# A change to a kernel

A Trainium2 kernel in raw Bass. Each change is traced through the code before it is run; then its result is given, and at the end why.

## The inputs

From the reference program:

~~~python
D_MODEL = 1024
BATCH = 1
SEQ = 512
DEPTH = 2
HEAD_DIM = 64
QBLOCK = 128
N_A = 8
N_B = 8
N_B_KV = 2
WINDOW = 128
N_C = 8
N_IDX = 8
D_IDX = 32
TOPK_MAX = 256
N_D = 8
Q_LORA = 256
KV_LORA = 128
QK_NOPE = 64
QK_ROPE = 32
V_DIM = 64
ROPE_THETA = 10000.0
REL_BUCKETS = 32
REL_MAX_EXACT = 16
REL_MAX_DIST = 128
REL_SLOTS = N_B + N_C
D_FF = 4 * D_MODEL
EPS = 1e-6
EVEN_SIZES = (N_A * HEAD_DIM, N_A * HEAD_DIM, N_A * HEAD_DIM, N_A,
              N_B * HEAD_DIM, N_B_KV * HEAD_DIM, N_B_KV * HEAD_DIM)
EVEN_IN = sum(EVEN_SIZES)
EVEN_OUT = N_A * HEAD_DIM + N_B * HEAD_DIM
ODD_SIZES = (N_C * HEAD_DIM, HEAD_DIM, HEAD_DIM,
             N_IDX * D_IDX, D_IDX, N_IDX,
             Q_LORA, KV_LORA, QK_ROPE)
ODD_IN = sum(ODD_SIZES)
ODD_OUT = N_C * HEAD_DIM + N_D * V_DIM
kernel_name = "hybrid_fox_swa_dsa_mla_trunk"
_drawn_inputs = setup_inputs
def setup_inputs(seed: int = 0) -> dict:
    key = jax.random.key(seed)
    ks = jax.random.split(key, 20)
    NE = (DEPTH + 1) // 2
    NO = DEPTH // 2
    f32 = jnp.float32
    def nrm(k, shape, fan_in):
        return jax.random.normal(k, shape, f32) * (fan_in ** -0.5)
    def gain(k, shape):
        return 1.0 + 0.02 * jax.random.normal(k, shape, f32)
    return {
        "x": jax.random.normal(ks[0], (BATCH, SEQ, D_MODEL), f32),
        "norm_mix_e": gain(ks[1], (NE, D_MODEL)),
        "w_in_e": nrm(ks[2], (NE, D_MODEL, EVEN_IN), D_MODEL),
        "b_forget": 2.0 + 0.5 * jax.random.normal(ks[3], (NE, N_A), f32),
        "sink_logits": 0.5 * jax.random.normal(ks[4], (NE, N_B), f32),
        "w_out_e": nrm(ks[5], (NE, EVEN_OUT, D_MODEL), EVEN_OUT),
        "norm_mix_o": gain(ks[6], (NO, D_MODEL)),
        "w_in_o": nrm(ks[7], (NO, D_MODEL, ODD_IN), D_MODEL),
        "norm_cq": gain(ks[8], (NO, Q_LORA)),
        "norm_ckv": gain(ks[9], (NO, KV_LORA)),
        "w_uq": nrm(ks[10], (NO, Q_LORA, N_D * (QK_NOPE + QK_ROPE)), Q_LORA),
        "w_ukv": nrm(ks[11], (NO, KV_LORA, N_D * (QK_NOPE + V_DIM)), KV_LORA),
        "w_out_o": nrm(ks[12], (NO, ODD_OUT, D_MODEL), ODD_OUT),
        "norm_mlp": gain(ks[13], (DEPTH, D_MODEL)),
        "w_mlp1": nrm(ks[14], (DEPTH, D_MODEL, D_FF), D_MODEL),
        "w_mlp2": nrm(ks[15], (DEPTH, D_FF, D_MODEL), D_FF),
        "rel_bias": 0.5 * jax.random.normal(ks[16], (REL_BUCKETS, REL_SLOTS), f32),
        "norm_final": gain(ks[17], (D_MODEL,)),
    }
def setup_inputs(seed=0):
    import zlib
    import numpy as np
    out = dict(_drawn_inputs(seed))
    spreads = {}
    factors = {'norm_mix_e': 4.436,
     'sink_logits': 8.0,
     'norm_mix_o': 5.97,
     'norm_cq': 8.0,
     'norm_ckv': 8.0,
     'norm_final': 2.868}
    for name, (base, spread) in spreads.items():
        noise = np.random.default_rng([zlib.crc32(name.encode()), seed]).standard_normal(out[name].shape)
        drawn = base * np.exp(spread * noise) if base else spread * noise
        out[name] = __import__('jax').numpy.asarray(drawn.astype(out[name].dtype))
    for name, factor in factors.items():
        out[name] = (out[name] * factor).astype(out[name].dtype)
    return out
~~~

## The kernel

This version passes the check below. Parts that the changes do not touch are left out, as marked.

~~~python
from contextlib import ExitStack
import numpy as np
import concourse.bass as bass
from concourse import mybir
F32 = mybir.dt.float32
F32R = mybir.dt.float32r
BF16 = mybir.dt.bfloat16
ALU = mybir.AluOpType
ACT = mybir.ActivationFunctionType
AX = mybir.AxisListType
P = 128
D = 1024
KT = D // P
S = 512
NQ = S // P
# ... lines 16 to 20 left out
HD = 64
NH = 8
# ... lines 23 to 33 left out
def shape_constants():
# ... lines 35 to 54 left out
    rope = np.zeros((P, S), np.float32)
    rope[0:64] = 1
    rope[64:96] = np.concatenate([cos, cos])
    rope[96:128] = np.concatenate([-sin, sin])
    causal = np.where(np.arange(P)[None, :] <= np.arange(P)[:, None], 0, NEG).astype(np.float32)
    fixed = np.concatenate([ident, hot, ident[::-1], causal], axis=1)
    return {"c_onehot": onehot, "c_fixed": np.ascontiguousarray(fixed), "c_rope": rope}
# ... lines 62 to 67 left out
def slab_plan():
    even = [("fa", 1536)] + [(f"ka{i}", 512 + P * i) for i in range(4)] + [(f"qa{i}", P * i) for i in range(4)] \
        + [(f"va{i}", 1024 + P * i) for i in range(4)] + [("kb", 2056), ("vb", 2184)] \
        + [(f"qb{i}", 1544 + P * i) for i in range(4)]
    odd = [("nar", 896), ("qi0", 640), ("qi1", 768), ("cq0", 936), ("cq1", 1064), ("ckv", 1192), ("kv", 512)] \
        + [(f"qc{i}", P * i) for i in range(4)]
    return even, odd
# ... lines 75 to 80 stand in the diff
N_MLP1 = N_OUT1 + KT
N_END = N_MLP1 + 2 * KT * GROUPS
NAR = N_IN1
GAIN = {"mix_e": 0, "mlp0": 8, "mix_o": 16, "mlp1": 24, "final": 32, "cq": 40, "ckv": 42}
N_GAIN = 43
def trunk(nc, x, norm_mix_e, w_in_e, b_forget, sink_logits, w_out_e, norm_mix_o, w_in_o, norm_cq, norm_ckv,
          w_uq, w_ukv, w_out_o, norm_mlp, w_mlp1, w_mlp2, rel_bias, norm_final,
          c_onehot, c_fixed, c_rope, out):
    with ExitStack() as ctx:
        def sb(name, shape, dt=F32):
            return ctx.enter_context(nc.sbuf_tensor(name, shape, dt))
        def sem(name):
            return ctx.enter_context(nc.semaphore(name))
        bank = [ctx.enter_context(nc.psum_tensor(f"bank{i}", [P, 512], F32)) for i in range(8)]
        bias_rows = nc.dram_tensor("bias_rows", (2 * NH, 1024), F32, kind="Internal").ap()
        xT = sb("xT", [P, KT, S])
        xh = sb("xh", [P, KT, S], F32R)
        xl = sb("xl", [P, KT, S], F32R)
# ... lines 99 to 102 left out
        rstd_q = sb("rstd_q", [P, S])
# ... lines 104 to 110 left out
        strip_raw = sb("strip_raw", [P, 2, S])
        strip_h = sb("strip_h", [P, 2, S], F32R)
        strip_l = sb("strip_l", [P, 2, S], F32R)
        rope = sb("rope", [P, S])
# ... lines 115 to 150 left out
        qb = (xh[:, 4:8, :], xl[:, 4:8, :])
# ... lines 152 to 165 left out
        qc = (xh[:, 0:4, :], xl[:, 0:4, :])
# ... lines 167 to 175 left out
        x_tok = [(praw[:, 0:512], praw[:, 512:1024]), (praw[:, 1024:1536], praw[:, 1536:2048]),
                 (tbuf_flat[:, 0:512], tbuf_flat[:, 512:1024]), (sqsum[:, :], rstd[:, :])]
# ... lines 178 to 183 stand in the diff
        g_rows = rstd_q[0:N_GAIN, 0:P]
        table = rstd_k[0:BUCKETS + 1, 2 * P:2 * P + 2 * NH]
        w_scaled = rstd_q[0:N_IDX, :]
# ... lines 187 to 204 left out
        slab_taken = sem("slab_taken")
        p_hi = sem("p_hi")
        p_lo = sem("p_lo")
# ... lines 208 to 225 left out
        scores_ready = sem("scores_ready")
        max_ready = sem("max_ready")
# ... lines 228 to 235 stand in the diff
        pt_lo = sem("pt_lo")
        o_ready = sem("o_ready")
        o_hi = sem("o_hi")
        o_lo = sem("o_lo")
        strip_loaded = [sem("strip_loaded0"), sem("strip_loaded1")]
        sink_set = sem("sink_set")
# ... lines 242 to 282 left out
        def weights_of(n):
            def block(w, col, width=P, row=0, rows=D):
                return w[row:row + rows, col:col + width].rearrange("(k p) n -> p k n", p=P)
            if n < N_OUT0:
                name, col = EVEN[n]
# ... lines 288 to 316 left out
        def out_tile(j):
            h = j % NH
            return {"A": 0, "B": 4, "C": 0, "D": 4}[attention(j)] + h // 2, 64 * (h % 2)
# ... lines 320 to 327 left out
        def out_bank(j):
            return bank[6] if j < 2 * NH else bank[7]
# ... lines 330 to 339 left out
        def low_pieces():
# ... lines 341 to 343 left out
            for k in range(2):
                src, dst = columns(uq_raw[:, k, :], 96), [columns(wuq[a][:, k, :], P) for a in range(2)]
# ... lines 346 to 352 left out
        def _(sp):
            def load_slab(n, src=None):
                if n >= 2:
                    sp.wait_ge(w_hi, n - 1)
                    sp.wait_ge(w_lo, n - 1)
# ... lines 358 to 364 left out
                src = weights_of(n)
                width = src.shape[2]
                dst = raw[:, n % 2, 0:KT * width].rearrange("p (k n) -> p k n", k=KT)
                sp.dma_start(dst, src).then_inc(raw_loaded[n % 2], 16)
            def load_mlp_group(layer, n0, g):
# ... lines 370 to 372 left out
                for s in range(2 * KT):
                    sp.wait_ge(w_hi, base + (s - 1))
                    sp.wait_ge(w_lo, base + (s - 1))
                    slot = (n0 + s) % 2
                    dst = raw[:, slot, :].rearrange("p (k n) -> p k n", k=KT)
                    if s < KT:
                        src = w1[:, :, bass.ds(g * D + P * s, P)]
                    else:
                        src = w2[:, bass.ds(g, 1), :, P * (s - KT):P * (s - KT + 1)]
                        dst = raw[:, slot, :].rearrange("p (o k n) -> p o k n", k=KT, o=1)
                    sp.dma_start(dst, src).then_inc(raw_loaded[slot], 16)
            def load_mlp(layer, n0):
                with sp.Fori(0, GROUPS) as g:
                    load_mlp_group(layer, n0, g)
            def load_strip(j):
                slot = j % 2
                if attention(j - 2) in "BC":
                    sp.wait_ge(prep_ready, prep_rank(j - 2) + 1)
# ... lines 391 to 394 left out
                src = bias_rows[row:row + 1, off:off + width + P - 1]
                src = bass.AP(src.tensor, src.offset, [[1, P], [1, width]])
                sp.dma_start(strip_raw[:, slot, c0:c0 + width], src).then_inc(strip_loaded[slot], 16)
            for a in range(3):
                sp.dma_start((praw[:, 0:1024], praw[:, 1024:2048], tbuf_flat)[a], x[0, P * a:P * (a + 1), :])\
                    .then_inc(x_loaded[a], 16)
            for half in range(2):
                sp.dma_start(x_tok[3][half], x[0, 3 * P:4 * P, 512 * half:512 * (half + 1)]).then_inc(x_loaded[3], 16)
            for key, src in (("mix_e", norm_mix_e[0]), ("mlp0", norm_mlp[0]), ("mix_o", norm_mix_o[0]),
                             ("mlp1", norm_mlp[1]), ("final", norm_final), ("cq", norm_cq[0]), ("ckv", norm_ckv[0])):
                rows = src.shape[0] // P
                sp.dma_start(g_rows[GAIN[key]:GAIN[key] + rows, :], src.rearrange("(t p) -> t p", p=P))\
# ... lines 407 to 409 left out
            for dst, src in ((rstd_k[:, 0:2 * P], c_fixed[:, P + NH:3 * P + NH]), (table[0:BUCKETS, :], rel_bias),
                             (onehot, c_onehot), (rope[:, :], c_rope), (bfor[:, :], b_forget.rearrange("a h -> h a")),
                             (sink_in[:, :], sink_logits.to_broadcast([P, NH]))):
                sp.dma_start(dst, src).then_inc(setup_loaded, 16)
            for n in range(2, 8):
                load_slab(n)
            sp.wait_ge(bias_copied, 1)
            sp.dma_start(bias_rows, bias_out).then_inc(bias_stored, 16)
# ... lines 418 to 424 stand in the diff
            sp.dma_start(uq_raw, w_uq[0].rearrange("(k p) n -> p k n", p=P)).then_inc(low_loaded, 16)
            sp.dma_start(ukv_raw, w_ukv[0]).then_inc(low_loaded, 16)
            for n in range(N_OUT0 + 4, N_MLP0):
                load_slab(n)
# ... lines 429 to 435 stand in the diff
                load_slab(n)
            load_mlp(1, N_MLP1)
            for a in range(NQ):
                sp.wait_ge(fin_v, a + 1)
                sp.wait_ge(fin_a, a + 1)
                sp.dma_start(out[0, P * a:P * (a + 1), :], otok[:, a % 2, :]).then_inc(out_stored[a % 2], 16)
            for a in range(2):
                sp.wait_ge(out_stored[a], 32)
        @block.tensor
        def _(pe):
# ... lines 446 to 463 left out
            def slab_tiles(n, ks, whole):
                pe.wait_ge(w_hi, n + 1)
                pe.wait_ge(w_lo, n + 1)
                for k in ks:
                    cols = slice(P * k, P * (k + 1))
                    last = product(pj(n)[:, :], (wh[:, n % 2, cols], wl[:, n % 2, cols]), (xh[:, k, :], xl[:, k, :]),
# ... lines 470 to 484 left out
            def turn_values(n, b):
                pe.wait_ge(slab_taken, n + 1)
# ... lines 487 to 490 left out
            def mlp_group(n0, H0, norm, g):
                base = n0 + 16 * g
                for s in range(2 * KT):
                    n = base + s
                    pe.wait_ge(slab_taken, n - 3)
# ... lines 496 to 506 left out
            def scores(j):
                kind, h, slot = attention(j), j % NH, j % 2
                r = 64 * (h % 2)
                if kind in "ABC":
                    pe.wait_ge(prep_ready, prep_rank(j) + 1)
# ... lines 512 to 521 stand in the diff
                for i, (blk, b, col, width, _) in enumerate(units(j)):
                    if i == 0 or units(j)[i - 1][1] != b:
                        if j not in (0, 2 * NH):
# ... lines 525 to 527 left out
                    if kind == "B":
# ... lines 529 to 542 left out
                        last = product(dst[:, 2:width], (qb[0][r:r + 64, t, qs], qb[1][r:r + 64, t, qs]),
                                       (kb[0][r:r + 64, kv, ks], kb[1][r:r + 64, kv, ks]), start=False)
                    else:
# ... lines 546 to 552 left out
                        elif kind == "D":
# ... lines 554 to 556 left out
                        else:
# ... lines 558 to 564 left out
                            last = product(dst, (qc[0][r:r + 64, t, qs], qc[1][r:r + 64, t, qs]),
# ... lines 566 to 568 left out
            def turn_probs(j):
                slot = j % 2
                if j == 0:
                    pe.wait_ge(slab_taken, N_OUT0)
                if j == 2 * NH:
                    pe.wait_ge(slab_taken, N_OUT1)
# ... lines 575 to 579 left out
                for i, (kt, b, col, q0, nq) in enumerate(parts):
                    if (i == 0 or parts[i - 1][1] != b):
                        before = [x for x in range(j) if x // (2 * NH) == j // (2 * NH) and any(bb == b for bb, _ in pt_banks(x))]
                        if before:
                            x = before[-1]
                            k = [bb for bb, _ in pt_banks(x)].index(b)
                            pe.wait_ge(pt_lo, pt_before(x) + k + 1)
                    for q in range(q0, q0 + nq, P):
                        blk = q // P
                        _, _, _, width, pcol = unit_of(j, blk)
# ... lines 590 to 597 left out
                            done = nc.tensor.transpose(dst, probs[:, slot, c:c + P], ident[:, :])
                    if i + 1 == len(parts) or parts[i + 1][1] != b:
                        done.then_inc(pt_ready, 1)
# ... lines 601 to 607 stand in the diff
                    pc = PT_COL[b] + col
                    t = h // 2
                    v = {"A": lambda a: va[a][:, kt, P * t:P * (t + 1)],
# ... lines 611 to 613 left out
                    last = product(out_bank(j)[:, q0:q0 + nq], (v(0), v(1)),
                                   (probT_h[:, pc:pc + nq], probT_l[:, pc:pc + nq]),
                                   start=i == 0, stop=i == 3, check=kind != "B")
# ... lines 617 to 623 stand in the diff
                if h == 2:
                    pe.wait_ge(slab_taken, N_OUT1)
                for k in range(2):
# ... lines 627 to 630 left out
            def latent_key(h):
# ... lines 632 to 635 left out
                product(latent_banks(h)[1][0:64, :], (wuk[0][:, HD * h:HD * (h + 1)], wuk[1][:, HD * h:HD * (h + 1)]),
                        ckv).then_inc(dq_ready, 1)
            def heads(first, last, steps):
                for s in steps:
                    if first <= s + 2 < last:
                        scores(s + 2)
                    if latent(first, s + 4):
                        latent_query((s + 4) % NH)
                    if first <= s:
                        values(s)
                    if first <= s + 1 < last:
                        turn_probs(s + 1)
                    if latent(first, s + 4):
# ... lines 649 to 662 stand in the diff
                    if n >= n0 + 4:
                        pe.wait_ge(slab_taken, n - 3)
                    slab_tiles(n, order, order)
# ... lines 666 to 683 left out
            for n in range(N_OUT0):
                name = EVEN[n][0]
# ... lines 686 to 692 stand in the diff
                if n == 1:
                    pe.wait_ge(memsets_done, 1)
                if n == 4:
                    bias_products()
                if EVEN[n][0] == "va1":
                    pe.wait_ge(bias_copied, 1)
                part = {1: lambda: sum_squares("mix_e"), 2: lambda: spread("mix_e")}.get(n)
                slab(n, n % 2, dst, (xh, xl), (lambda k: pe.wait_ge(xg_lo, k + 1)) if n == 0 else None, width,
                     part, KT - 1 if n == 1 else 5)
                prev = EVEN[n - 1][0] if n else ""
                if prev in ("va0", "va1", "va2", "va3", "vb"):
                    v = [e[0] for e in EVEN if e[0][0] == "v"].index(prev)
                    if v >= 2:
                        pe.wait_ge(p_lo, n - 2)
                    turn_values(n - 1, 1 + v % 2)
            heads(0, 2 * NH, steps0[2:-1])
            out_projection(N_OUT0, 0, 16)
            mlp(N_MLP0, 0, "mlp0")
            def input_slab(i, norm_part=None, after=KT - 1):
                n = N_IN1 + i
                pe.wait_ge(slab_taken, n - 3)
                slab(n, n % 2, pj(n)[:, :], (xh, xl), (lambda k: pe.wait_ge(xg_lo, 2 * KT + k + 1)) if i == 0 else None,
# ... lines 715 to 719 left out
            pe.wait_ge(wi_scaled, 1)
            for a in range(NQ):
# ... lines 722 to 728 stand in the diff
                    if i:
                        pe.wait_ge(relu_ready, 3 * (i - 1) + blk)
# ... lines 731 to 734 left out
                n = N_IN1 + 4 + i // 4
                if i % 4 == 0:
                    pe.wait_ge(slab_taken, n - 3)
# ... lines 738 to 744 stand in the diff
                ts = slice(P * a, P * (a + 1))
                product(bank[1 + a % 2][:, :], (ckv[0][:, ts], ckv[1][:, ts]), wuv).then_inc(dv_ready, 1)
# ... lines 747 to 752 left out
            turn_values(N_IN1 + 6, 3)
# ... lines 754 to 761 left out
            out_projection(N_OUT1, 16, 32)
            mlp(N_MLP1, KT * GROUPS, "mlp1")
            pe.wait_ge(slab_taken, N_END)
# ... lines 765 to 776 left out
        def _(act):
            def copy(dst, src, scale=1.0):
                return nc.scalar.activation(dst, src, ACT.Copy, scale=scale)
            def split(slot, loaded, free, width=P):
# ... lines 781 to 783 left out
                copy(wh[:, slot, 0:KT * width], raw[:, slot, 0:KT * width]).then_inc(w_hi, 1)
# ... lines 785 to 787 left out
            def square(norm, m, src, wait=None):
# ... lines 789 to 798 left out
                nc.scalar.activation(dst, src, ACT.Square).then_inc(sq_ready, 1)
# ... lines 800 to 802 left out
            def normed_hi(norm, m):
                copy(normed(norm)[0][:, m, :], xT[:, m, :], gain[:, GAIN[norm] + m:GAIN[norm] + m + 1]).then_inc(xg_hi, 1)
            def projected(p, name, n):
# ... lines 806 to 820 left out
                act.wait_ge(slab_taken, n + 1)
# ... lines 822 to 828 left out
                elif name == "nar":
                    copy(w_scaled, t[32:32 + N_IDX, :], float(N_IDX ** -0.5)).then_inc(wi_scaled, 1)
# ... lines 831 to 841 left out
                elif name[0:2] == "cq" or name == "ckv":
# ... lines 843 to 846 left out
                    copy(cq[0][:, m, :] if norm == "cq" else ckv[0], t, gain[:, g:g + 1]).then_inc(p_hi, 1)
                else:
                    i = int(name[2])
                    dst = {"ka": ka, "qa": qa, "qb": qb, "qc": qc, "qi": qi}[name[0:2]][0][:, i, :]
                    src = {"qb": qb_raw, "qc": qc_raw}.get(name[0:2])
                    copy(dst, src[i] if src else t).then_inc(p_hi, 1)
            def forget_gate(p):
# ... lines 854 to 860 left out
                copy(fl[0:NH, :], rstd_q[0:NH, :]).then_inc(p_hi, 1)
            def hidden(n, slot, H):
                act.wait_ge(h32, H + 1)
                copy(hid[0][:, slot, :], sq[:, slot % 2, :]).then_inc(h_hi, 1)
            def mlp_group(n0, H0, g, norm=None, low=False):
                for s in range(2 * KT):
# ... lines 867 to 872 left out
                    elif norm:
                        m = s - KT
                        square(norm, m, xT[:, m, :], (slab_taken, n + 1))
                        if norm == "final":
                            copy(xT[:, m, :], xT[:, m, :], gain[:, GAIN[norm] + m:GAIN[norm] + m + 1]).then_inc(xg_hi, 1)
                        else:
                            normed_hi(norm, m)
                        if low:
                            if m == 0:
                                act.wait_ge(low_loaded, 32)
                            src, dst = low_pieces()[m]
                            copy(dst[0], src).then_inc(low_hi, 1)
# ... lines 885 to 889 left out
            def strip(j):
# ... lines 891 to 897 left out
                copy(strip_h[:, slot, 0:width], strip_raw[:, slot, 0:width]).then_inc(strip_hi_ready, 1)
            def factors_of_sums(j):
# ... lines 900 to 903 left out
                for blk, _, _, _, _ in units(j):
                    copy(diag[slot][:, P * blk:P * (blk + 1)], ident, rsum[:, slot, blk:blk + 1]).then_inc(diag_made, 1)
            def heads(first, last, steps):
                for s in steps:
                    if first <= s + 3 < last and attention(s + 3) in "BC":
                        strip(s + 3)
                    if latent(first, s + 1):
                        factors_of_sums(s + 1)
                    if first <= s:
                        for k, (b, w) in enumerate(pt_banks(s)):
# ... lines 914 to 916 left out
                            copy(probT_h[:, PT_COL[b]:PT_COL[b] + w], bank[b][:, 0:w]).then_inc(pt_hi, 1)
                    if latent(first, s + 3):
# ... lines 919 to 928 stand in the diff
                        if j >= 2:
                            act.wait_ge(pt_ready, pt_before(j - 1))
# ... lines 931 to 936 left out
                            if i + 1 == len(us) or us[i + 1][1] != b:
                                e.then_inc(exp_done, 1)
# ... lines 939 to 944 stand in the diff
                        act.wait_ge(dq_t, h + 1)
                        copy(qd[0][0:96, slot, :], tbuf[0:96, 0, :]).then_inc(dq_hi, 1)
            def out_projection(n0, norm):
                for m in range(KT):
# ... lines 949 to 951 left out
                    square(norm, m, xT[:, m, :], (slab_taken, n + 1))
                    normed_hi(norm, m)
            act.dma_start(fixed[:, :], c_fixed[:, 0:P + NH]).then_inc(fixed_loaded, 16)
            def x_part(a):
                act.wait_ge(x_turned, 2 * a + 1)
                copy(xT[:, 0:4, P * a:P * (a + 1)],
# ... lines 958 to 964 left out
            copy(gain[:, :], bank[0][:, 0:N_GAIN]).then_inc(setup_act, 1)
# ... lines 966 to 977 left out
            copy(sinks[:, :, 0], sink_in[:, :])
            copy(ident_b[:, :], ident)
            copy(flip_r[:, :], rstd_k[:, 0:P])
            copy(causal[:, :], rstd_k[:, P:2 * P])
# ... lines 982 to 984 left out
            projected(0, "fa", 0)
            projected(1, EVEN[1][0], 1)
            projected(2, EVEN[2][0], 2)
            act.wait_ge(bias_made, 1)
            for c in range(2):
                last = copy(bias_out[:, 512 * c:512 * (c + 1)], bank[1 + c][0:2 * NH, :])
            last.then_inc(bias_copied, 1)
            steps = head_steps(0, 2 * NH)
            for n in range(4, N_OUT0):
                if n == N_OUT0 - 1:
                    heads(0, 2 * NH, steps[:2])
                split_slab(n + 2)
# ... lines 997 to 1008 stand in the diff
            projected(p0, "nar", N_IN1)
            projected(p0 + 1, "qi0", N_IN1 + 1)
            split_slab(N_IN1 + 4)
            projected(p0 + 2, "qi1", N_IN1 + 2)
            split_slab(N_IN1 + 5)
            projected(p0 + 3, "cq0", N_IN1 + 3)
            for i in range(N_IDX):
# ... lines 1016 to 1024 left out
                if i == 5:
                    split_slab(N_IN1 + 6)
                    projected(p0 + 4, "cq1", N_IN1 + 4)
            act.wait_ge(kr_rotated, 1)
            for slot in range(2):
                last = copy(kr[0][:, slot, :], kr32)
            last.then_inc(kr_hi, 1)
            def latent_values_hi(a):
                act.wait_ge(diag_ready, NORMS.index("ckv") + 1)
                act.wait_ge(dv_ready, a + 1)
                copy(vd[0][:, a, :], bank[1 + a % 2][:, :], fin[:, 3, a:a + 1]).then_inc(dv_hi, 1)
            steps = head_steps(2 * NH, 4 * NH)
            for i in range(5, len(ODD)):
                n = N_IN1 + i
                if i == 6:
                    projected(p0 + 5, "ckv", n - 1)
                    root("cq")
                if i == 8:
                    root("ckv")
                    projected(p0 + 6, "kv", N_IN1 + 6)
# ... lines 1045 to 1054 left out
            out_projection(N_OUT1, "mlp1")
# ... lines 1056 to 1058 left out
            for a in range(NQ):
# ... lines 1060 to 1062 left out
                copy(otok[:, a % 2, 512:1024], bank[1 + (2 * a + 1) % 6][:, :], fin[:, 3, a:a + 1]).then_inc(fin_a, 1)
        @block.gpsimd
        def _(pool):
            def sub(dst, a, b):
                return nc.gpsimd.tensor_tensor(dst, a, b, ALU.subtract)
            def split(slot, n, width=P):
                pool.wait_ge(w_hi, n + 1)
                c = slice(0, KT * width)
                sub(wl[:, slot, c], raw[:, slot, c], wh[:, slot, c].bitcast(F32)).then_inc(w_lo, 1)
# ... lines 1072 to 1075 left out
            def low(m):
                src, dst = low_pieces()[m]
                pool.wait_ge(low_hi, m + 1)
                sub(dst[1], src, dst[0].bitcast(F32)).then_inc(low_lo, 1)
            def prepare(j):
                slot, h = j % 2, j % NH
                if attention(j) == "A":
                    if j == 0:
                        pool.wait_ge(p_lo, 1)
# ... lines 1085 to 1088 left out
                elif attention(j) in "BC":
                    width = S
                    if attention(j) == "B":
                        width = 258
                        if h >= 2:
                            pool.wait_ge(prep_ready, prep_rank(j - 2) + 1)
                        nc.gpsimd.tensor_copy(strip_raw[:, slot, 0:2], sinks[:, h, :]).then_inc(sink_set, 1)
                    pool.wait_ge(strip_hi_ready, t5_rank(j) + 1)
                    sub(strip_l[:, slot, 0:width], strip_raw[:, slot, 0:width],
# ... lines 1098 to 1114 stand in the diff
                    pool.wait_ge(dq_lo, 2 * h)
                else:
                    pool.wait_ge(w_lo, N_OUT1)
                pool.wait_ge(dq_taken, 2 * h + 1)
                nc.gpsimd.tensor_tensor(tbuf[64:96, 0, :], tbuf[64:96, 0, :], sq[64:96, 0, :], ALU.add).then_inc(dq_t, 1)
            def split_query(j):
# ... lines 1121 to 1123 left out
                sub(qd[1][0:96, slot, :], tbuf[0:96, 0, :], qd[0][0:96, slot, :].bitcast(F32)).then_inc(dq_lo, 1)
            def split_key(j):
                h, slot = j % NH, j % 2
                pool.wait_ge(dq_hi, 2 * h + 2)
                sub(kd[1][0:HD, slot, :], tbuf[0:HD, 1, :], kd[0][0:HD, slot, :].bitcast(F32)).then_inc(dq_lo, 1)
            for n in range(N_OUT0 + 2):
                if n in (N_OUT0 - 4, N_OUT0 - 3):
                    prepare(n - (N_OUT0 - 4))
                split(n % 2, n, NH if n == 0 else P)
            heads(0, 2 * NH, head_steps(0, 2 * NH))
            for n in range(N_OUT0 + 2, N_MLP0):
                split(n % 2, n)
            mlp(N_MLP0, GROUPS - 1)
            for n in range(N_IN1 - 2 * KT, N_IN1 + 7):
                split(n % 2, n)
                m = n - (N_IN1 - KT) - 2
# ... lines 1140 to 1148 left out
            for n in range(N_IN1 + 7, N_OUT1 + 2):
                split(n % 2, n)
                if n == N_OUT1 - 1:
                    heads(2 * NH, 4 * NH, steps[:1])
                if n == N_OUT1:
                    heads(2 * NH, 4 * NH, steps[1:2])
            heads(2 * NH, 4 * NH, steps[2:])
            for n in range(N_OUT1 + 2, N_MLP1):
# ... lines 1157 to 1159 left out
        def _(dve):
# ... lines 1161 to 1164 left out
            def sub(dst, a, b):
                return v.tensor_tensor(dst, a, f(b), ALU.subtract)
# ... lines 1167 to 1190 left out
            def rsqrt(norm, dst):
                spread_factors(norm)
# ... lines 1193 to 1199 stand in the diff
                    .then_inc(slab_taken, 1)
            def add_squares(norm, m):
# ... lines 1202 to 1205 left out
            def normed_lo(norm, m):
                T = XG_BEFORE[norm] + m
                dve.wait_ge(xg_hi, T + 1)
                hi, lo = (t[:, m, :] for t in normed(norm))
                v.scalar_tensor_tensor(lo, xT[:, m, :], gain[:, GAIN[norm] + m:GAIN[norm] + m + 1],
                                       f(hi), ALU.mult, ALU.subtract).then_inc(xg_lo, 1)
            def projected(p, name, n):
                t = tbuf[:, n % 2, :]
                dve.wait_ge(p_hi, p + 1)
                if name == "fa":
                    own.link(sub(fl[32:32 + NH, :], rstd_q[0:NH, :], fl[0:NH, :]))
                    v.tensor_scalar(gb[64:64 + NH, :], f(fl[0:NH, :]), -1.0, None, ALU.mult)
                    last = v.tensor_scalar(gb[96:96 + NH, :], f(fl[32:32 + NH, :]), -1.0, None, ALU.mult)
                elif name == "vb":
                    b = bank[1][:, :].rearrange("p (a c) -> p a c", a=NQ)
                    for kv in range(2):
                        hi, lo = (vb[a][:, kv, :].rearrange("p (a c) -> p a c", a=NQ) for a in range(2))
                        for d in range(2):
                            c = slice(HD * d, HD * (d + 1))
                            last = sub(lo[:, :, c], b[:, :, HD * kv:HD * (kv + 1)], hi[:, :, c])
                elif name[0:2] == "va":
                    i = int(name[2])
                    c = slice(P * i, P * (i + 1))
                    last = sub(va[1][:, :, c], bank[1 + i % 2][:, :].rearrange("p (a c) -> p a c", a=NQ), va[0][:, :, c])
                elif name == "kb":
                    for kv in range(2):
                        rows = slice(HD * kv, HD * (kv + 1))
                        for d in range(2):
                            last = sub(kb[1][HD * d:HD * (d + 1), kv, :], t[rows, :], kb[0][rows, kv, :])
                elif name == "nar":
                    for r in range(0, P, 32):
                        last = sub(ki[1][r:r + 32, :], t[0:32, :], ki[0][0:32, :])
                elif name == "kv":
                    for d in range(2):
                        sub(kc[1][HD * d:HD * (d + 1), :], t[0:HD, :], kc[0][0:HD, :])
                    b = bank[3][:, :].rearrange("p (a c) -> p a c", a=NQ)
                    for d in range(2):
                        c = slice(HD * d, HD * (d + 1))
                        last = sub(vc[1][:, :, c], b[:, :, HD:P], vc[0][:, :, c])
                elif name[0:2] == "cq" or name == "ckv":
                    norm = "cq" if name[0:2] == "cq" else "ckv"
                    m = int(name[2]) if norm == "cq" else 0
                    hi, lo = (cq[0][:, m, :], cq[1][:, m, :]) if norm == "cq" else ckv
# ... lines 1249 to 1251 left out
                    last = v.scalar_tensor_tensor(lo, t, gain[:, g:g + 1], f(hi), ALU.mult, ALU.subtract)
                else:
                    i = int(name[2])
                    pair = {"ka": ka, "qa": qa, "qb": qb, "qc": qc, "qi": qi}[name[0:2]]
                    src = {"qb": qb_raw, "qc": qc_raw}.get(name[0:2])
                    last = sub(pair[1][:, i, :], src[i] if src else t, pair[0][:, i, :])
                last.then_inc(p_lo, 1)
            def forget_gate():
# ... lines 1260 to 1263 left out
                v.tensor_scalar(t0, t0, bfor[:, :], None, ALU.add).then_inc(slab_taken, 1)
                dve.wait_ge(slab_taken, 1)
# ... lines 1266 to 1278 left out
            def mlp_group(n0, H0, g, norm=None):
                for s in range(2 * KT):
# ... lines 1281 to 1283 left out
                    if s < KT:
                        H = 8 * g + (H0 + s)
                        t, h = tbuf[:, s % 2, :], sq[:, s % 2, :]
                        v.tensor_tensor(t, ps, rstd[:, :], ALU.mult).then_inc(slab_taken, 1)
                        dve.wait_ge(slab_taken, n + 1)
# ... lines 1289 to 1292 left out
                        sub(hid[1][:, s, :], h, hid[0][:, s, :]).then_inc(h_lo, 1)
                    else:
                        m = s - KT
                        v.tensor_tensor(xT[:, m, :], ps, xT[:, m, :], ALU.add).then_inc(slab_taken, 1)
# ... lines 1297 to 1306 left out
            def out_projection(n0, norm):
                for m in range(KT):
                    dve.wait_ge(slab_done, n0 + m + 1)
                    v.tensor_tensor(xT[:, m, :], pj(n0 + m)[:, :], xT[:, m, :], ALU.add).then_inc(slab_taken, 1)
# ... lines 1311 to 1313 left out
            def maxima(j):
# ... lines 1315 to 1317 left out
                for i, (blk, b, col, w, _) in enumerate(us):
# ... lines 1319 to 1330 left out
            def normalise(j):
                sums(j)
                dve.wait_ge(rsum_ready, j + 1)
# ... lines 1334 to 1343 stand in the diff
                        for k, (b, w) in enumerate(pt_banks(s)):
                            dve.wait_ge(pt_hi, pt_before(s) + k + 1)
                            c = slice(PT_COL[b], PT_COL[b] + w)
                            sub(probT_l[:, c], bank[b][:, 0:w], probT_h[:, c]).then_inc(pt_lo, 1)
                    if first <= s + 2 < last:
                        maxima(s + 2)
                    if first <= s + 1 < last and attention(s + 1) != "D":
                        normalise(s + 1)
                    if latent(first, s + 4):
                        take_latent_query(s + 4)
                    if latent(first, s + 2):
# ... lines 1355 to 1362 stand in the diff
                        v.tensor_scalar(mask_c[:, :], score[:, :], 0.5 * TAKEN, NEG, ALU.is_gt, ALU.mult)\
                            .then_inc(mask_ready, 1)
            def take_latent_query(j):
                h = j % NH
                scale = float((HD + ROPE) ** -0.5)
# ... lines 1368 to 1370 left out
                v.scalar_tensor_tensor(tbuf[0:96, 0, :], latent_banks(h)[0][0:96, :], scale, rstd_q[0:96, :], ALU.mult, ALU.mult)
                v.scalar_tensor_tensor(sq[64:96, 0, :], latent_banks(h)[0][96:128, :], scale, rstd_q[96:128, :],
                                       ALU.mult, ALU.mult).then_inc(dq_taken, 1)
            def take_latent_key(j):
# ... lines 1375 to 1378 left out
                v.tensor_tensor(tbuf[0:HD, 1, :], latent_banks(h)[1][0:HD, :], rstd_k[0:HD, :], ALU.mult).then_inc(dq_taken, 1)
# ... lines 1380 to 1388 left out
            def rotate(t, dst):
                a, b = sq[64:96, 0, :], sq[64:96, 1, :]
                v.tensor_tensor(a, t[64:96, :], rope[64:96, :], ALU.mult)
                own.link(v.tensor_tensor(b, t[96:128, :], rope[96:128, :], ALU.mult))
# ... lines 1393 to 1412 left out
            for n in range(1, len(EVEN) - 4):
                take_slab(n, HD ** -0.5 if EVEN[n][0][0] == "q" else 1.0)
                projected(n - 1, EVEN[n - 1][0], n - 1)
            projected(len(EVEN) - 5, "vb", len(EVEN) - 5)
# ... lines 1417 to 1419 left out
            for i in range(4):
                if i == 3:
# ... lines 1422 to 1433 stand in the diff
            rotate(tbuf[:, N_IN1 % 2, :], kr32).then_inc(kr_rotated, 1)
            for i in (1, 2):
                take_slab(N_IN1 + i)
                projected(p0 + i - 1, ODD[i - 1][0], N_IN1 + i - 1)
            take_slab(N_IN1 + 3)
            projected(p0 + 2, "qi1", N_IN1 + 2)
# ... lines 1440 to 1443 left out
            projected(p0 + 3, "cq0", N_IN1 + 3)
            for i in range(N_IDX):
# ... lines 1446 to 1456 left out
                if i == 4:
                    take_slab(N_IN1 + 4)
                if i == 5:
                    projected(p0 + 4, "cq1", N_IN1 + 4)
            dve.wait_ge(kr_hi, 1)
            for slot in range(2):
                last = sub(kr[1][:, slot, :], kr32, kr[0][:, slot, :])
# ... lines 1464 to 1470 left out
            for i in range(5, len(ODD)):
                n = N_IN1 + i
# ... lines 1473 to 1476 left out
                else:
                    take_slab(n, HD ** -0.5, qc_raw[i - 7])
                if i == 5:
                    projected(p0 + 5, "ckv", n)
                    spread_factors("cq")
                if i == 6:
                    take_factors("cq", rstd_q[:, :], rope[:, :])
# ... lines 1484 to 1522 left out
~~~

## The check

Each version is built for the chip and then run in the instruction-level simulator with its race detector on. The run must end, and the outputs must be finite and agree with the reference within bounds. A version can fail by a data race, a semaphore race, a deadlock, NaN or inf, wrong values, a read of memory that it has not written, or a refusal by the build. The simulator fills memory that was never written with NaN and refuses most reads of bytes that still belong to an earlier tile.

## Change 1, to the kernel above

~~~diff
--- before.py
+++ after.py
@@ -75,6 +75,7 @@
 EVEN, ODD = slab_plan()
 N_IN0 = 0
 N_OUT0 = N_IN0 + len(EVEN)
+SPLIT0 = len(EVEN) - 4
 N_MLP0 = N_OUT0 + KT
 N_IN1 = N_MLP0 + 2 * KT * GROUPS
 N_OUT1 = N_IN1 + len(ODD)
@@ -178,6 +179,8 @@
         otok = praw[:, 0:2048].rearrange("p (a n) -> p a n", a=2)
         qb_raw = [sq[:, 0, :], sq[:, 1, :], strip_raw[:, 0, :], strip_raw[:, 1, :]]
         qc_raw = [rope[:, :], strip_raw[:, 0, :], strip_raw[:, 1, :], rstd[:, :]]
+        late = {0: (qb[0], qb[1], qb_raw), 2 * NH: (qc[0], qc[1], qc_raw)}
+        o_raw = {0: rstd_q, 2 * NH: rope}
         diag = [sqsum, sq[:, 1, :]]
         onehot = strip_raw[0:BUCKETS + 1, :, :].rearrange("p a b -> p (a b)")
         bias_out = strip_raw[0:2 * NH, :, :].rearrange("p a b -> p (a b)")
@@ -228,8 +231,8 @@
         exp_done = sem("exp_done")
         rsum_ready = sem("rsum_ready")
         diag_made = sem("diag_made")
-        qc_hi = sem("qc_hi")
-        qc_lo = sem("qc_lo")
+        late_hi = sem("late_hi")
+        late_lo = sem("late_lo")
         probs_ready = sem("probs_ready")
         pt_ready = sem("pt_ready")
         pt_hi = sem("pt_hi")
@@ -418,7 +421,7 @@
             for n in range(8, N_OUT0 + 4):
                 load_slab(n)
             sp.wait_ge(bias_stored, 16)
-            sp.wait_ge(p_lo, len(EVEN))
+            sp.wait_ge(late_lo, 4)
             for j in range(NH, 2 * NH):
                 load_strip(j)
             sp.wait_ge(pt_ready, pt_before(2 * NH))
@@ -429,7 +432,7 @@
             load_mlp(0, N_MLP0)
             for n in range(N_IN1, N_OUT1 + 4):
                 load_slab(n)
-            sp.wait_ge(qc_lo, 4)
+            sp.wait_ge(late_lo, 8)
             for j in range(3 * NH, 4 * NH):
                 load_strip(j)
             for n in range(N_OUT1 + 4, N_MLP1):
@@ -512,10 +515,10 @@
                 if kind == "D":
                     pe.wait_ge(dq_lo, 2 * (h + 1))
                 if j == NH:
-                    pe.wait_ge(p_lo, len(EVEN))
+                    pe.wait_ge(late_lo, 4)
                 if j == 3 * NH:
                     pe.wait_ge(mask_ready, 1)
-                    pe.wait_ge(qc_lo, 4)
+                    pe.wait_ge(late_lo, 8)
                 if j == 2 * NH:
                     pe.wait_ge(dv_lo, 4)
                     pe.wait_ge(dq_taken, 4)
@@ -601,7 +604,7 @@
             def values(j):
                 kind, h = attention(j), j % NH
                 if j not in (0, 2 * NH):
-                    pe.wait_ge(o_lo, j)
+                    pe.wait_ge(o_hi, j)
                 for i, (kt, b, col, q0, nq) in enumerate(pt_parts(j)):
                     k = [bb for bb, _ in pt_banks(j)].index(b)
                     pe.wait_ge(pt_lo, pt_before(j) + k + 1)
@@ -617,7 +620,7 @@
                 last.then_inc(o_ready, 1)
             def latent_query(h):
                 if h == 0:
-                    pe.wait_ge(p_lo, len(EVEN) + 7)
+                    pe.wait_ge(p_lo, SPLIT0 + 7)
                     pe.wait_ge(low_lo, KT)
                 else:
                     pe.wait_ge(dq_taken, 2 * h)
@@ -649,14 +652,14 @@
                         latent_key((s + 4) % NH)
             def out_projection(n0, first, last):
                 order = out_order(first)
-                pe.wait_ge(o_lo, last - 2)
+                pe.wait_ge(o_lo, last // 2 - 1)
                 slab_tiles(n0, order[:-1], order)
                 values(last - 1)
                 pe.wait_ge(pt_lo, pt_before(last))
                 early = 3 if pj(n0 + 1) is not out_bank(last - 1) else 0
                 if early:
                     slab_tiles(n0 + 1, order[:early], order)
-                pe.wait_ge(o_lo, last)
+                pe.wait_ge(o_lo, last // 2)
                 slab_tiles(n0, order[-1:], order)
                 slab_tiles(n0 + 1, order[early:], order)
                 for n in range(n0 + 2, n0 + KT):
@@ -686,7 +689,7 @@
                 if n >= 4:
                     pe.wait_ge(slab_taken, n - 3)
                 if n == N_OUT0 - 1:
-                    pe.wait_ge(p_lo, len(EVEN) - 4)
+                    pe.wait_ge(p_lo, SPLIT0)
                     heads(0, 2 * NH, steps0[:2])
                 width = NH if name == "fa" else P
                 dst = pj(n)[0:NH, :] if name == "fa" else pj(n)[:, :]
@@ -722,7 +725,7 @@
                 last = nc.tensor.transpose(bank[3][:, 8 * a:8 * a + 8], w_scaled[:, P * a:P * (a + 1)],
                                            ident[0:8, 0:8])
             last.then_inc(wi_turned, 1)
-            pe.wait_ge(p_lo, len(EVEN) + 3)
+            pe.wait_ge(p_lo, SPLIT0 + 3)
             for i in range(N_IDX):
                 r = 32 * (i % 4)
                 for blk in (1, 2, 3):
@@ -738,7 +741,7 @@
                 slab_tiles(n, [2 * (i % 4), 2 * (i % 4) + 1], range(KT))
             def latent_values(a):
                 if a == 0:
-                    pe.wait_ge(p_lo, len(EVEN) + 6)
+                    pe.wait_ge(p_lo, SPLIT0 + 6)
                     pe.wait_ge(low_lo, KT)
                 if a >= 2:
                     pe.wait_ge(dv_lo, a - 1)
@@ -919,10 +922,11 @@
                         h, slot = (s + 3) % NH, (s + 3) % 2
                         act.wait_ge(dq_taken, 2 * h + 2)
                         copy(kd[0][0:HD, slot, :], tbuf[0:HD, 1, :]).then_inc(dq_hi, 1)
-                    if first == 2 * NH and 0 <= s - first < 4:
+                    if 0 <= s - first < 4:
                         i = s - first
-                        act.wait_ge(slab_taken, N_OUT1 - 3 + i)
-                        copy(qc[0][:, i, :], qc_raw[i]).then_inc(qc_hi, 1)
+                        act.wait_ge(slab_taken, N_OUT1 if first else N_OUT0)
+                        hi, _, src = late[first]
+                        copy(hi[:, i, :], src[i]).then_inc(late_hi, 1)
                     if first <= s + 2 < last:
                         j = s + 2
                         slot = j % 2
@@ -939,6 +943,12 @@
                     if first <= s:
                         tile, r = out_tile(s)
                         act.wait_ge(o_ready, s + 1)
+                        if s == first:
+                            if first:
+                                act.wait_ge(late_lo, 5)
+                        elif s % 2 == 0:
+                            act.wait_ge(o_lo, s // 2)
+                        copy(o_raw[first][r:r + HD, :], out_bank(s)[r:r + HD, :])
                         copy(xh[r:r + HD, tile, :], out_bank(s)[r:r + HD, :]).then_inc(o_hi, 1)
                     if latent(first, s + 4):
                         h, slot = (s + 4) % NH, (s + 4) % 2
@@ -997,12 +1007,10 @@
                 if n <= len(EVEN) - 4:
                     projected(n - 1, EVEN[n - 1][0], n - 1)
             heads(0, 2 * NH, steps[2:3])
-            for n in range(N_OUT0 - 4, N_OUT0):
-                projected(n, EVEN[n][0], n)
             heads(0, 2 * NH, steps[3:])
             out_projection(N_OUT0, "mlp0")
             mlp(N_MLP0, 0, "mlp0", "mix_o", low=True)
-            p0 = len(EVEN)
+            p0 = SPLIT0
             root("mix_o")
             split_slab(N_IN1 + 2)
             split_slab(N_IN1 + 3)
@@ -1098,17 +1106,22 @@
                         strip_h[:, slot, 0:width].bitcast(F32)).then_inc(prep_ready, 1)
             def heads(first, last, steps):
                 for s in steps:
-                    if first == 2 * NH and 0 <= s - first < 4:
-                        i = s - first
-                        pool.wait_ge(qc_hi, i + 1)
-                        sub(qc[1][:, i, :], qc_raw[i], qc[0][:, i, :].bitcast(F32)).then_inc(qc_lo, 1)
                     if first <= s + 3 < last and s + 3 >= 2:
                         prepare(s + 3)
+                    if 0 <= s - first < 4:
+                        i = s - first
+                        hi, lo, src = late[first]
+                        pool.wait_ge(late_hi, i + (5 if first else 1))
+                        sub(lo[:, i, :], src[i], hi[:, i, :].bitcast(F32)).then_inc(late_lo, 1)
                     if latent(first, s + 3):
                         split_key(s + 3)
                     if latent(first, s + 4):
                         rotate_query(s + 4)
                         split_query(s + 4)
+                    if first <= s and s % 2:
+                        tile, _ = out_tile(s)
+                        pool.wait_ge(o_hi, s + 1)
+                        sub(xl[:, tile, :], o_raw[first][:, :], xh[:, tile, :].bitcast(F32)).then_inc(o_lo, 1)
             def rotate_query(j):
                 h = j % NH
                 if h:
@@ -1193,7 +1206,7 @@
                 take_factors(norm, dst)
             def take_slab(n, scale=1.0, dst=None):
                 dve.wait_ge(slab_done, n + 1)
-                rank = n if n < N_OUT0 else len(EVEN) + n - N_IN1
+                rank = n if n < N_OUT0 else SPLIT0 + n - N_IN1
                 if rank >= 3 and dst is None:
                     dve.wait_ge(p_lo, rank - 1)
                 v.scalar_tensor_tensor(tbuf[:, n % 2, :] if dst is None else dst, pj(n)[:, :], scale, rstd[:, :], ALU.mult, ALU.mult)\
@@ -1334,10 +1347,6 @@
                 for blk, _, _, w, pc in units(j):
                     pr = probs[:, j % 2, pc:pc + w]
                     v.tensor_scalar(pr, pr, rsum[:, j % 2, blk:blk + 1], None, ALU.mult).then_inc(probs_ready, 1)
-            def outputs_lo(j):
-                tile, r = out_tile(j)
-                dve.wait_ge(o_hi, j + 1)
-                sub(xl[r:r + HD, tile, :], out_bank(j)[r:r + HD, :], xh[r:r + HD, tile, :]).then_inc(o_lo, 1)
             def heads(first, last, steps):
                 for s in steps:
                     if first <= s:
@@ -1355,8 +1364,6 @@
                         sums(s + 2)
                     if first == 2 * NH and 0 <= s + 2 - first < ROUNDS - EARLY_ROUNDS:
                         top8()
-                    if first <= s:
-                        outputs_lo(s)
                     if latent(first, s + 4):
                         take_latent_key(s + 4)
                     if first == 2 * NH and s + 2 - first == ROUNDS - EARLY_ROUNDS:
@@ -1422,12 +1429,10 @@
                     heads(0, 2 * NH, steps[:2])
                 take_slab(N_OUT0 - 4 + i, HD ** -0.5, qb_raw[i])
             heads(0, 2 * NH, steps[2:3])
-            for n in range(N_OUT0 - 4, N_OUT0):
-                projected(n, EVEN[n][0], n)
             heads(0, 2 * NH, steps[3:])
             out_projection(N_OUT0, "mlp0")
             mlp(N_MLP0, 0, "mlp0", "mix_o")
-            p0 = len(EVEN)
+            p0 = SPLIT0
             rsqrt("mix_o", rstd[:, :])
             take_slab(N_IN1)
             dve.wait_ge(slab_taken, N_IN1 + 1)
~~~

### Trace

1. Hunks in order.
   - `SPLIT0 = len(EVEN) - 4`.
   - `late` groups the `qb`/`qc` pairs with their raw sources; `o_raw` is `rstd_q` in phase 0 and `rope` in phase 2.
   - `qc_hi`/`qc_lo` become `late_hi`/`late_lo`.
   - SP and PE waits on `p_lo, len(EVEN)` become `late_lo, 4`; `qc_lo, 4` becomes `late_lo, 8`.
   - `values` waits `o_hi, j`; `latent_query` waits `SPLIT0 + 7`; `out_projection` uses `o_lo` at half counts; the other `p_lo` waits use `SPLIT0`.
   - ScalarE: late high parts in both phases, and an extra copy of the output into `o_raw`. The loop of four `qb` `projected` calls goes.
   - GpSimd: `prepare` moves first, late low parts in both phases, and `xl` per pair of heads.
   - VectorE: rank uses `SPLIT0`; `outputs_lo` and the four `projected` calls go.

2. Counts of `p_hi`/`p_lo`. EVEN has 1+4+4+4+2+4 = 19 entries, so `N_OUT0` = 19 and `SPLIT0` = 15. VectorE runs `projected(n - 1, ...)` for n = 1..14, then `projected(len(EVEN) - 5, "vb", ...)`: 15 increments. ScalarE's `if n <= len(EVEN) - 4` ends with rank 14: also 15. Phase 2 starts at `p0 = SPLIT0` on both engines. `take_slab` at N_IN1+3 has rank 18 and waits `p_lo` 17, which is ranks 0..16, including N_IN1+1, the last user of that `tbuf` slot. PE's 15+3, 15+6 and 15+7 keep their former distances. The counts agree.

3. Lifetime of the phase 0 queries. `qb_raw` is `sq` slots 0 and 1 and `strip_raw` slots 0 and 1, written by `take_slab(N_OUT0 - 4 + i, ..., qb_raw[i])`. They are now read at s = 0..3, a little later than before. Who could overwrite them? `load_strip(8)` follows `sp.wait_ge(late_lo, 4)`. GpSimd writes `strip_raw[:, slot, 0:2]` in `prepare(8)` at s = 5, after its own reads at s = 2, 3 on the same partitions, and after `late_hi` has covered ScalarE's reads. `sq` is next written by `square` in the out projection; by then ScalarE has passed `o_lo, 7` at s = 14, beyond GpSimd's s = 3. The diagonal in `sq[:, 1, :]` belongs to phase 2. Nothing printed overwrites them early.

4. Destination of the phase 0 queries: `xh[:, 4:8]` and `xl[:, 4:8]`, the normed input of the slabs. ScalarE waits `slab_taken, N_OUT0` = 19 before each late copy, so all 19 slabs have finished reading. GpSimd's `xl` write follows `late_hi, i + 1`. PE's `scores(8)` waits `late_lo, 4`. The former phase 2 thresholds `N_OUT1 - 3 + i` become the stronger `N_OUT1`. Can that hang? PE's `turn_probs(16)` already waits `slab_taken, N_OUT1` before `values(16)`, so that count never depends on ScalarE's step 16.

5. Phase 2 late counts. GpSimd waits `late_hi` 5, 6, 7, 8 and produces `late_lo` 5..8 after phase 0's 4. `scores(24)` and SP's phase 2 strips wait 8. Each semaphore has one incrementing engine.

6. `o_raw[16]` is `rope`, which is also `qc_raw[0]`. Does the output copy at s = 16 destroy an unread query? ScalarE's high copy comes earlier in that step, and `act.wait_ge(late_lo, 5)` covers GpSimd's read of `rope` for i = 0. GpSimd step 16 issues `prepare(19)`, a D head with no printed work, and then the late sub, so the wait can be met. `rope` as a factor was used before `take_slab` overwrote it, and `take_latent_query` reads `rstd_q`. Closed by that wait.

7. `o_raw[0]` is `rstd_q`. Its earlier readers include the gain rows and, in the `fa` path, ScalarE's copy into `fl` and VectorE's sub in `projected`, which precede `p_lo` 1. VectorE then reaches `slab_taken` 19, on which ScalarE waits at s = 0. Afterwards `w_scaled` and the `cq` factors write it again in phase 2, after PE's `o_lo, 8` and the slabs behind that. No printed view needs it in between; left-out aliases cannot be checked.

8. Reuse of `o_raw` by pair. s = 0 writes rows 0:64, s = 1 rows 64:128, then GpSimd waits `o_hi, 2` and reads all 128 rows. At s = 2 ScalarE waits `o_lo, 1`; s = 3 follows it in order. At s = 14 it waits 7. At s = 18 it waits 9: eight from phase 0 and one from s = 17. At s = 30 it waits 15. Every row is written before GpSimd reads it. Operands are SBUF only, as the Trainium skill requires for GpSimd, which cannot access PSUM.

9. Output into tiles that hold queries. B head j = 8 writes `xh[0:64, 4]` after `o_ready`, hence after its scores. Head 9 reads rows 64:128. GpSimd overwrites all of `xl` tile 4 only after `o_hi, 10`, when both heads are finished. C heads have the same layout in tiles 0..3.

10. PSUM output bank. `values(j)` waits `o_hi, j`. Both reads of the bank are now ScalarE's, and the increment is on the second. The Trainium skill gives ScalarE a strict FIFO queue, and the base likewise puts one increment on the last of two copies (`bias_copied`, `kr_hi`). VectorE no longer reads this bank, so no reader is left uncovered.

11. Waits lost with `outputs_lo`. VectorE used to wait `o_hi, s + 1`, so does its next `probT_l` write race with PE's `values(s)`? At step s+1 it first waits `pt_hi` of s+1; ScalarE issues that copy after its own `o_ready, s + 1` wait in step s. The ordering survives. The same `pt_hi` wait orders `maxima(s+2)` behind ScalarE's step s-1. `take_latent_key(s+4)` also lost the wait, but for s below `first` (keys of heads 1..3) `outputs_lo` never ran, so its slot guard must stand elsewhere; lines 1375 to 1378 are left out.

12. A cycle among ScalarE, GpSimd and PE? ScalarE at even s waits GpSimd's step s-1; that needs `o_hi, s`, from ScalarE's step s-1. GpSimd's earlier parts of step s-1 need `late_hi`, `dq_hi`, `strip_hi_ready` or `dq_taken` of step s-1. The query's `dq_hi` comes after ScalarE's output copy, but in that same step s-1, and the waits right at that copy name no GpSimd work of its own step except `late_lo, 5` at 16. There GpSimd issues the late sub before `split_key` and `rotate_query`. No cycle.

13. Out projection. The first wait is 7 (15 in phase 2), covering heads up to 13 (29), all but the last tile; the second is 8 (16), covering both heads of it. `values(15)` needs `o_hi, 15` from ScalarE's step 14, whose `o_lo, 7` comes from GpSimd's step 13. It can be met.

14. Weighing. No fault follows from the printed lines. The riskiest new access is ScalarE's write of `rope` at s = 16 while GpSimd may still read it as `qc_raw[0]`; `act.wait_ge(late_lo, 5)` closes it. The residue is unseen aliases of `rstd_q` and unseen guards in the latent path. The version is expected to pass.

Verdict before the run: it passes the check (chance of passing: 85 in 100).

### Result

The version failed with a data race.

~~~text
RaceCondition: Single-core race (core 0)
WRITE(strip_raw) without proper synchronization with prior op READ(strip_raw) which is Pool instruction #36, but this WRITE is only synchronized with Pool instructions through #35.
Prior Instruction I-7601 :  PL TensorTensor wait:S[late_hi]>=3 out=[dt.float32r@xl_set+3072:[[4096, 128], [1, 512]]] in=[dt.float32@strip_raw_set:[[1024, 128], [1, 512]], dt.float32@xh_set+3072:[[4096, 128], [1, 512]]] op=AluOpType.subtract  update:S[late_lo]++1
Current Instruction I-7610 :  PL TensorCopy out=[dt.float32@strip_raw_set:[[1024, 128], [1, 2]]] in=[dt.float32@sinks_set:[[16, 128], [1, 2]]]  update:S[sink_set]++1
~~~

## Trying a fix

The prior instruction is GpSimd's late subtraction at s = 2: it waits `late_hi` 3, reads `qb_raw[2]`, which is `strip_raw[:, 0, :]`, and raises `late_lo`. The current one is GpSimd's `tensor_copy` of `sinks` in `prepare(8)`, issued at s = 5, which writes columns 0:2 of those rows. GpSimd's program order is no completion, and its waits reach only its instruction #35, not #36. The change set this off with `sub(lo[:, i, :], src[i], ...)` in phase 0; `if h >= 2` gives heads 8 and 9 no wait. Head 9 has the same slip against the read of slot 1 at s = 3. Both copies need the four late subtractions complete. The `late_lo` waits of SP and PE do not hold GpSimd, so the wait belongs before its copy.

~~~diff
--- before.py
+++ after.py
@@ -1101,4 +1101,6 @@
                         if h >= 2:
                             pool.wait_ge(prep_ready, prep_rank(j - 2) + 1)
+                        else:
+                            pool.wait_ge(late_lo, 4)
                         nc.gpsimd.tensor_copy(strip_raw[:, slot, 0:2], sinks[:, h, :]).then_inc(sink_set, 1)
                     pool.wait_ge(strip_hi_ready, t5_rank(j) + 1)
~~~

Heads 8 and 9 now copy their sinks only after `late_lo` reaches 4, so both slots of `strip_raw` have been read. The four increments come from steps 0 to 3, before `prepare(8)` at s = 5, so no deadlock follows, and the fifth belongs to phase 2, after this wait. Later heads keep `prep_ready`. What remains is a second fault behind this one: an unseen alias of `rstd_q`, or a guard in the latent path that `outputs_lo` used to supply. Chance of passing: 77 in 100.

The patched version passed the check.

The run confirms that the added wait ends the reported race and that nothing else in the check fails; the patched version was not run on a chip. The patch cures the fault and keeps the whole change. "Both copies need the four late subtractions complete" is too strong: head 8 needs the first three, head 9 all four, so head 8 waits for one more than it must. "Head 9 has the same slip" is wrong too, as far as the printed lines show. `prepare(8)` waits `strip_hi_ready` before `prepare(9)` is issued. That count comes from ScalarE's conversion of head 8's strip, which SP loads only after `sp.wait_ge(late_lo, 4)`. So SP's wait does hold GpSimd's copy for head 9 through this chain, though not the copy for head 8. ScalarE's own wait for that load is in the left-out lines 891 to 897, so this link is inferred. No run tested the two heads separately.

## Why change 1 failed

The rule that decides the case is the race detector's: issue order on one Pool queue does not order a write after an earlier read. Before the change VectorE made the low parts, so no GpSimd read of the query rows stood ahead of the sinks copy.

Both instructions cover 128 partitions from partition 0, so the same core serves the same partitions. The Trainium skill's GPSIMD reference says a core starts the next instruction after finishing its share of the previous one. On that account only the checker objects, and the patch adds an order for head 8 that the chip already kept.

The trace in hindsight. The forecast was wrong at step 3. It found the exact pair, `prepare(8)` at s = 5 writing `strip_raw[:, slot, 0:2]`, and closed it with "after its own reads at s = 2, 3 on the same partitions". That assumed program order on GpSimd would satisfy the race detector. No semaphore was quoted for GpSimd's own reads; `late_hi` covers only ScalarE's.

The printed code showed the gap: no printed GpSimd line of the failing version waits on `late_lo`. For later heads `prepare` waits for GpSimd's own `prep_ready` before the copy, a sign that same-engine order needs a semaphore here.

Step 14 is false where it says that no fault follows from the printed lines, and its forecast of a pass failed with it. It ranked the `rope` write as the riskiest access, though `act.wait_ge(late_lo, 5)` closes that one; the unguarded pair had already been dismissed.

To carry over. When a change moves a read of a buffer onto the engine that later overwrites it, look for a wait before the overwrite that rests on that read's completion, directly or through other engines' waits, including in branches that skip the usual wait. The race detector here did not accept Pool issue order, even where the same core serves both accesses.
